# A change to a kernel

A Trainium2 kernel in Tile. Each change is traced through the code before it is run; then its result is given, and at the end why.

## The inputs

From the reference program:

~~~python
D_MODEL = 1024
BATCH = 1
SEQ = 128
DEPTH = 1
DEC_BATCH = 1
DEC_SEQ = 2048
PAST_LEN = 128
GRID_W = 64
D_MIX = D_MODEL
D_CONV = D_MIX // 2
D_MLSTM = D_MIX - D_CONV
N_HEADS = 4
HEAD_DIM = D_MLSTM // N_HEADS
N_GATES = 4 * N_HEADS
D_IN = 3 * D_CONV + 4 * D_MLSTM + N_GATES
D_FF = ((8 * D_MODEL // 3 + 127) // 128) * 128
CHUNK = 128
EPS = 1e-6
kernel_name = 'hymba_conv_mlstm_diffusion_step'
_drawn_inputs = setup_inputs
def setup_inputs(seed: int = 0) -> dict:
    key = jax.random.key(seed)
    ks = jax.random.split(key, 24)
    nrm = lambda k, shape, scale: scale * jax.random.normal(k, shape, jnp.float32)
    forget_bias = jnp.linspace(3.0, 6.0, N_HEADS)
    gate_offset = jnp.zeros((4, N_HEADS), jnp.float32).at[1].set(forget_bias).at[3].set(forget_bias)
    return {
        'x_prompt': nrm(ks[0], (BATCH, SEQ, D_MODEL), 1.0),
        'x_sample': nrm(ks[1], (DEC_BATCH, DEC_SEQ, D_MODEL), 1.0),
        'state_C': nrm(ks[2], (DEC_BATCH, DEPTH, 2, N_HEADS, HEAD_DIM, HEAD_DIM), 0.5),
        'state_n': nrm(ks[3], (DEC_BATCH, DEPTH, 2, N_HEADS, HEAD_DIM), 0.5),
        'state_m': nrm(ks[4], (DEC_BATCH, DEPTH, 2, N_HEADS), 1.0),
        'c': nrm(ks[5], (DEC_BATCH, D_MODEL), 1.0),
        'c_ctx': nrm(ks[6], (D_MODEL,), 1.0),
        'w_mod': nrm(ks[7], (DEPTH, D_MODEL, 6 * D_MODEL), D_MODEL ** -0.5),
        'b_mod': nrm(ks[8], (DEPTH, 6 * D_MODEL), 0.02),
        'norm1': 1.0 + nrm(ks[9], (DEPTH, D_MODEL), 0.02),
        'w_in': nrm(ks[10], (DEPTH, D_MODEL, D_IN), D_MODEL ** -0.5),
        'b_gate': gate_offset + nrm(ks[11], (DEPTH, 4, N_HEADS), 0.1),
        'conv_sc_w': nrm(ks[12], (DEPTH, 3, D_CONV), 3 ** -0.5),
        'conv_sc_b': nrm(ks[13], (DEPTH, D_CONV), 0.02),
        'mh_norm': 1.0 + nrm(ks[14], (DEPTH, D_MLSTM), 0.02),
        'w_out': nrm(ks[15], (DEPTH, D_MIX, D_MODEL), D_MIX ** -0.5),
        'norm2': 1.0 + nrm(ks[16], (DEPTH, D_MODEL), 0.02),
        'w_up': nrm(ks[17], (DEPTH, D_MODEL, 2 * D_FF), D_MODEL ** -0.5),
        'conv_ffn_w': nrm(ks[18], (DEPTH, 3, 2 * D_FF), 3 ** -0.5),
        'conv_ffn_b': nrm(ks[19], (DEPTH, 2 * D_FF), 0.02),
        'w_down': nrm(ks[20], (DEPTH, D_FF, D_MODEL), D_FF ** -0.5),
        'final_norm': 1.0 + nrm(ks[21], (D_MODEL,), 0.02),
    }
def setup_inputs(seed=0):
    import zlib
    import numpy as np
    out = dict(_drawn_inputs(seed))
    spreads = {}
    factors = {'state_C': 8.0,
     'state_n': 8.0,
     'state_m': 8.0,
     'conv_sc_b': 6.361,
     'mh_norm': 8.0,
     'norm2': 5.013,
     'conv_ffn_b': 6.142,
     'final_norm': 2.752}
    for name, (base, spread) in spreads.items():
        noise = np.random.default_rng([zlib.crc32(name.encode()), seed]).standard_normal(out[name].shape)
        drawn = base * np.exp(spread * noise) if base else spread * noise
        out[name] = __import__('jax').numpy.asarray(drawn.astype(out[name].dtype))
    for name, factor in factors.items():
        out[name] = (out[name] * factor).astype(out[name].dtype)
    return out
~~~

## The kernel

This version passes the check below. Parts that the changes do not touch are left out, as marked.

~~~python
from contextlib import ExitStack
from itertools import chain, islice
import numpy as np
import concourse.bass as bass
import concourse.tile as tile
from concourse import mybir
from concourse._compat import with_exitstack
F32 = mybir.dt.float32
F32R = mybir.dt.float32r
AF = mybir.ActivationFunctionType
ALU = mybir.AluOpType
AX = mybir.AxisListType
PSUM = bass.MemoryType.PSUM
DRAM = bass.MemoryType.DRAM
P = 128
D = 1024
KT = 8
NCH = 17
T = NCH * P
NL = 16
H = 4
GW = 64
FT = 22
EPS = 1e-6
QS = 128 ** -0.5
NEG = -1.0e30
WN = 1056
BL = [(i, min(384, T - i)) for i in range(0, T, 384)]
BA = (0, 1, 2)
BB = (3, 4, 5)
def bc(ap, shape):
    return ap.to_broadcast(shape)
def chunks(b):
    t0, n = BL[b]
    return range(t0 // P, (t0 + n) // P)
def spans(t0, t1):
    return [(a, b, v) for a, b, v in ((t0, min(t1, P), 0), (max(t0, P), t1, 1)) if a < b]
@with_exitstack
def hymba_kernel(ctx: ExitStack, tc: tile.TileContext, I, O):
    nc = tc.nc
    V, S, G, PE, Q = nc.vector, nc.scalar, nc.gpsimd, nc.tensor, nc.sync
    dr = ctx.enter_context(tc.tile_pool(name="dr", bufs=1, space=DRAM))
    cst = ctx.enter_context(tc.tile_pool(name="cst", bufs=1))
    hp_ = ctx.enter_context(tc.tile_pool(name="hp", bufs=3))
    wp = ctx.enter_context(tc.tile_pool(name="wp", bufs=4))
    xp = ctx.enter_context(tc.tile_pool(name="xp", bufs=2))
    pa = ctx.enter_context(tc.tile_pool(name="pa", bufs=4, space=PSUM))
    pst = ctx.enter_context(tc.tile_pool(name="pst", bufs=1, space=PSUM))
    kD = dr.tile([H, P, T], F32, name="kD")
    qD = dr.tile([H, P, T], F32, name="qD")
    oD = dr.tile([H, P, T], F32, name="oD")
    vD = dr.tile([NCH, P, H, 129], F32, name="vD")
    sD = dr.tile([2, NL, P, 2, 2, 129], F32, name="sD")
    nD = dr.tile([NCH * H, 2, 2, P], F32, name="nD")
    yD = dr.tile([KT, P, T], F32, name="yD")
    xD = dr.tile([KT, P, T], F32, name="xD")
    eD = dr.tile([2 * FT, P, P], F32, name="eD")
    def const(name, src, shape, pool=cst):
        t = pool.tile(shape, F32, name=name)
        Q.dma_start(t, src)
        return t
    cs = const("cs", I["cc"], [P, KT, 2])
    ident = cst.tile([P, P], F32, name="ident")
    ones = cst.tile([P, P], F32, name="ones")
    V.memset(ones, 1.0)
    mhalf = cst.tile([P, 4], F32, name="mhalf")
    V.memset(mhalf, -0.5)
    csil = cst.tile([P, KT, 2], F32, name="csil")
    S.activation(csil, cs, AF.Silu)
    modT = cst.tile([P, 48, 2], F32, name="modT")
    ab = cst.tile([P, 2, KT, 2], F32, name="ab")
    rc = cst.tile([P, NCH], F32, name="rc")
    bmod = cst.tile([P, 48], F32, name="bmod")
    nrm = cst.tile([P, 3, KT], F32, name="nrm")
    def load_w(src, n=1024):
        st = wp.tile([P, WN], F32, name="wst", bufs=2)
        Q.dma_start(st[:, :n], src)
        wh = wp.tile([P, WN], F32R, name="wh")
        S.activation(wh[:, :n], st[:, :n], AF.Copy)
        wl = wp.tile([P, WN], F32R, name="wl")
        for a in (0, n // 2):
            G.tensor_sub(wl[:, a:a + n // 2], st[:, a:a + n // 2], wh[:, a:a + n // 2].bitcast(F32))
        return wh, wl
    def affine(n, k0, k1):
        s0 = 8 if n == 0 else 32
        V.scalar_tensor_tensor(ab[:, n, k0:k1], modT[:, s0 + k0:s0 + k1, :], 1.0,
                               bc(nrm[:, n, k0:k1, None], [P, k1 - k0, 2]), op0=ALU.add, op1=ALU.mult)
    def inv_rms(ss, n, r):
        nch = (n + P - 1) // P
        ps = pst.tile([P, 512], F32, name="st")
        for i in range(nch):
            w = min(P, n - i * P)
            PE.matmul(ps[:w, i:i + 1], ss[:, i * P:i * P + w], ones[:, 0:1], start=True, stop=True)
        for i0, i1, w in ((0, n // P, P), (n // P, nch, n % P)):
            if i0 < i1 and w:
                V.tensor_scalar(r[:w, i0:i1], ps[:w, i0:i1], 1.0 / D, EPS, op0=ALU.mult, op1=ALU.add)
                G.tensor_tensor(r[:w, i0:i1], r[:w, i0:i1], mhalf[:w, i0:i1], op=ALU.pow)
    def spread(r, n):
        ps = pst.tile([P, 512], F32, name="st")
        for i in range((n + P - 1) // P):
            w = min(P, n - i * P)
            PE.matmul(ps[:, i * P:i * P + w], bc(r[:w, i:i + 1], [w, P]), ident[:w, :w], start=True, stop=True)
        return ps
    def load_x(b, src, pool, name, bufs):
        t0, n = BL[b]
        xt = []
        for kh in range(2):
            x = pool.tile([P, 4, 384], F32, name=name, bufs=bufs)
            Q.dma_start(x[:, :, :n], src[4 * kh:4 * kh + 4, :, t0:t0 + n].rearrange("k p t -> p k t"))
            xt.append(x)
        return xt
    def rcol(b):
        t0, n = BL[b]
        return rc[:, t0 // P:(t0 + n) // P]
    def squares(b, xt):
        n = BL[b][1]
        ss = sqp.tile([P, 384], F32, name="ss")
        for k in range(KT):
            x = xt[k // 4][:, k % 4, :n]
            if k == 0:
                S.activation(ss[:, :n], x, AF.Square)
                continue
            sq = sqp.tile([P, 384], F32, name="sq")
            S.activation(sq[:, :n], x, AF.Square)
            V.tensor_add(ss[:, :n], ss[:, :n], sq[:, :n])
        return ss
    def apply(b, xt, norm):
        t0, n = BL[b]
        rb = spread(rcol(b), n)
        hH = hp_.tile([P, KT, 384], F32R, name="hH")
        hL = hp_.tile([P, KT, 384], F32R, name="hL")
        sh = 0 if norm == 0 else 24
        for k in range(KT):
            x = xt[k // 4][:, k % 4]
            for a, e, v in spans(t0, t0 + n):
                a, e = a - t0, e - t0
                V.scalar_tensor_tensor(x[:, a:e], x[:, a:e], ab[:, norm, k, v:v + 1], rb[:, a:e],
                                       op0=ALU.mult, op1=ALU.mult)
                sv = modT[:, sh + k, v:v + 1]
                if k % 2 == 0:
                    S.activation(hH[:, k, a:e], x[:, a:e], AF.Identity, bias=sv)
                    V.scalar_tensor_tensor(hL[:, k, a:e], x[:, a:e], sv, hH[:, k, a:e].bitcast(F32),
                                           op0=ALU.add, op1=ALU.subtract)
                else:
                    S.activation(x[:, a:e], x[:, a:e], AF.Identity, bias=sv)
                    S.activation(hH[:, k, a:e], x[:, a:e], AF.Copy)
                    G.tensor_sub(hL[:, k, a:e], x[:, a:e], hH[:, k, a:e].bitcast(F32))
        return hH, hL
    def make_h(b, src, norm):
        return apply(b, load_x(b, src, xp, "xt", 2), norm)
    def gemm(w, h, n):
        (wh, wl), (hH, hL) = w, h
        acc = pa.tile([P, 512], F32, name="acc")
        for k in range(KT):
            w_h, w_l = wh[:, k * P:(k + 1) * P], wl[:, k * P:(k + 1) * P]
            PE.matmul(acc[:, :n], w_h, hH[:, k, :n], start=(k == 0), stop=False)
            PE.matmul(acc[:, :n], w_h, hL[:, k, :n], start=False, stop=False)
            PE.matmul(acc[:, :n], w_l, hH[:, k, :n], start=False, stop=(k == KT - 1))
        return acc
    with ExitStack() as ph1:
        sqp = ph1.enter_context(tc.tile_pool(name="sqp", bufs=2))
        rp = ph1.enter_context(tc.tile_pool(name="rp", bufs=4))
        gp = ph1.enter_context(tc.tile_pool(name="gp", bufs=1))
        pm = ph1.enter_context(tc.tile_pool(name="pm", bufs=1, space=PSUM))
        maskN = gp.tile([P, 2, P], F32, name="maskN")
        bgate = gp.tile([P, 16], F32, name="bgate")
        scw = gp.tile([P, 4, 4], F32, name="scw")
        mhn = gp.tile([P, 4], F32, name="mhn")
        gates = gp.tile([P, NCH, 16], F32, name="gates")
        def load_vg(j):
            return [load_w(I["w_vg"][j, kk], WN) for kk in range(2)]
        def vg(blocks, hs, ws):
            for b in blocks:
                hH, hL = hs[b]
                for j in range(2):
                    for c in chunks(b):
                        o = c * P - BL[b][0]
                        acc = pa.tile([P, 512], F32, name="acc")
                        for k in range(KT):
                            w_h, w_l = (x[:, (k % 4) * 264:(k % 4 + 1) * 264] for x in ws[2 * j + k // 4])
                            a_h, a_l = hH[:, k, o:o + P], hL[:, k, o:o + P]
                            PE.matmul(acc[:, :264], a_h, w_h, start=(k == 0), stop=False)
                            PE.matmul(acc[:, :264], a_h, w_l, start=False, stop=False)
                            PE.matmul(acc[:, :264], a_l, w_h, start=False, stop=(k == KT - 1))
                        r = rp.tile([P, 2, 129], F32, name="rv")
                        G.memset(r[:, :, 128:129], 1.0)
                        S.activation(r[:, :, :P], acc[:, :256].rearrange("p (h d) -> p h d", h=2), AF.Copy)
                        Q.dma_start(vD[c][:, 2 * j:2 * j + 2], r)
                        V.tensor_add(gates[:, c, j * 8:(j + 1) * 8], acc[:, 256:264],
                                     bgate[:, j * 8:(j + 1) * 8])
                        yield
        def head(w, b, h, hs, dst, func, scale):
            t0, n = BL[b]
            acc = gemm(w, hs[b], n)
            r = rp.tile([P, 384], F32, name="row")
            S.activation(r[:, :n], acc[:, :n], func, scale=scale)
            Q.dma_start(dst[h][:, t0:t0 + n], r[:, :n])
        def heads(blocks, hs, w0, dst, func, scale, by_block=False):
            if by_block:
                ws = [load_w(I["w_in"][w0 + h]) for h in range(H)]
# ... lines 201 to 210 left out
        def shortconv(blocks, hs):
            for m in range(4):
                wc, wx, wb = (load_w(I["w_in"][o + m]) for o in (4, 8, 0))
                for b in blocks:
                    t0, n = BL[b]
                    acc = gemm(wc, hs[b], n)
                    cr = rp.tile([P, 384], F32, name="cr", bufs=2)
# ... lines 218 to 221 left out
                    yr = rp.tile([P, 384], F32, name="yr", bufs=2)
# ... lines 223 to 236 left out
        def out_proj(grps):
            for grp in grps:
                ys, sss = [], []
                for b in grp:
                    t0, n = BL[b]
                    yH = hp_.tile([P, KT, 384], F32R, name="hH")
                    yL = hp_.tile([P, KT, 384], F32R, name="hL")
                    for kh in range(2):
                        yt = xp.tile([P, 4, 384], F32, name="xt")
                        Q.dma_start(yt[:, :, :n], yD[4 * kh:4 * kh + 4, :, t0:t0 + n].rearrange("k p t -> p k t"))
                        for k in range(4):
                            S.activation(yH[:, 4 * kh + k, :n], yt[:, k, :n], AF.Copy)
                            V.tensor_sub(yL[:, 4 * kh + k, :n], yt[:, k, :n], yH[:, 4 * kh + k, :n].bitcast(F32))
                    ys.append((yH, yL))
                    sss.append(sqp.tile([P, 384], F32, name="ss"))
                for m in range(KT):
                    w = load_w(I["w_out"][m])
                    for b, y, ss in zip(grp, ys, sss):
                        t0, n = BL[b]
                        xr = rp.tile([P, 384], F32, name="row")
                        Q.dma_start(xr[:, :n], I["x"][m][:, t0:t0 + n])
                        acc = gemm(w, y, n)
                        for a, e, v in spans(t0, t0 + n):
# ... lines 260 to 265 left out
                        else:
                            sq = sqp.tile([P, 384], F32, name="sq")
# ... lines 268 to 270 left out
                for b, ss in zip(grp, sss):
                    inv_rms(ss, BL[b][1], rcol(b))
        def run(g, side=None, every=1):
            for i, _ in enumerate(g):
                if side and i % every == 0:
                    next(side, None)
        hs = {}
        with tc.tile_pool(name="start", bufs=1) as stp:
            def mod_pe(mt):
                st = stp.tile([P, 1024], F32, name="wm", bufs=5)
                Q.dma_start(st, I["w_mod"][mt])
                ps = pa.tile([P, 512], F32, name="acc")
                for k in range(KT):
                    PE.matmul(ps[:, :P], st[:, k * P:(k + 1) * P], bc(csil[:, k, None, :], [P, 64, 2]),
                              start=(k == 0), stop=(k == KT - 1))
                V.tensor_scalar(modT[:, mt, :], ps[:, :2], bmod[:, mt:mt + 1], None, op0=ALU.add)
            def mods(k0, k1):
                for k in range(k0, k1):
                    mod_pe(8 + k)
                    mod_pe(k)
                    affine(0, k, k + 1)
            Q.dma_start(bmod, I["b_mod"])
            Q.dma_start(nrm, I["norms"])
            Q.dma_start(ident, I["ident"])
            ws = load_vg(0)
            mods(0, 2)
            xs = {3: load_x(3, I["x"], xp, "xt", 2)}
            ss = squares(3, xs[3])
            mods(2, 5)
            inv_rms(ss, 384, rcol(3))
            mods(5, 8)
            hs[3] = apply(3, xs[3], 0)
            ws += load_vg(1)
            Q.dma_start(bgate, I["b_gate"].to_broadcast([P, 16]))
            Q.dma_start(scw, I["conv_sc_w"])
            Q.dma_start(mhn, I["mh_norm"])
            Q.dma_start(maskN, I["maskN"])
            cB = stp.tile([P, 2, 1024], F32, name="cB")
            Q.dma_start(cB.rearrange("p v f -> p (v f)"), I["cr"].to_broadcast([P, 2048]))
            S.activation(cB, cB, AF.Silu)
            def mod_dve():
                for mt in range(16, 48):
                    st = stp.tile([P, 1024], F32, name="wm", bufs=5)
                    Q.dma_start(st, I["w_modr"][mt - 16])
                    t = stp.tile([P, 2], F32, name="mt", bufs=2)
                    for v in range(2):
                        jk = pm.tile([P, 2, 512], F32, name="y")
                        V.scalar_tensor_tensor(jk.rearrange("p a b -> p (a b)"), st, 1.0, cB[:, v], op0=ALU.mult, op1=ALU.mult,
                                               accum_out=t[:, v:v + 1])
                    V.tensor_scalar(modT[:, mt, :], t, bmod[:, mt:mt + 1], None, op0=ALU.add)
                    if mt == 39:
                        affine(1, 0, KT)
                    yield
            def prep(b):
                xs[b] = load_x(b, I["x"], stp, "xs", 4)
                ss = squares(b, xs[b])
                yield
                inv_rms(ss, BL[b][1], rcol(b))
                yield
                hs[b] = apply(b, xs[b], 0)
                yield
            def first_stats():
                for b in BA:
                    ss = squares(b, load_x(b, I["x"], xp, "xt", 2))
                    yield
                    inv_rms(ss, BL[b][1], rcol(b))
                    yield
            side = chain(first_stats(), mod_dve())
            run(vg((3,), hs, ws), prep(4), 2)
            run(vg((4,), hs, ws), prep(5), 2)
            run(vg((5,), hs, ws))
            run(heads(BB, hs, 16, kD, AF.Copy, 1.0), side, 2)
            run(heads(BB, hs, 12, qD, AF.Copy, QS), side, 2)
            run(shortconv(BB, hs), side)
            run(side)
# ... lines 346 to 349 left out
        ml = ph1.enter_context(tc.tile_pool(name="ml", bufs=1))
        WG, EM, AC = range(3)
        def row_scans(ls, ir, groups, m_in, dst):
            b = gt.tile([P, P], F32, name="rb")
            a = gt.tile([P, P], F32, name="ra")
            am = gt.tile([P, P], F32, name="rm")
            e = gt.tile([P, 2], F32, name="re")
# ... lines 357 to 367 left out
            dec = gt.tile([P, 2], F32, name="rd")
            nl = gt.tile([P, 2], F32, name="rl")
# ... lines 370 to 374 left out
            o = gt.tile([P, 3, P], F32, name="ro")
            wi = gt.tile([P, P], F32, name="rw")
# ... lines 377 to 388 left out
        def gate_phase():
            ic = gt.tile([P, 136], F32, name="ic")
            fc = gt.tile([P, 136], F32, name="fc")
# ... lines 392 to 396 left out
            e = gt.tile([P, 136], F32, name="fe")
# ... lines 398 to 402 left out
            ls = gt.tile([P, P], F32, name="ls")
            ir = gt.tile([P, P], F32, name="ir")
            for t, o in ((fc, ls), (ic, ir)):
                ps = pm.tile([P, 512], F32, name="S")
                PE.transpose(ps[:, :P], t[:, :P], ident)
                V.tensor_copy(o, ps[:, :P])
            sm0 = gt.tile([1, 8], F32, name="sm0")
            Q.dma_start(sm0, I["state_m"])
            def lat_m(e):
                yield
                ps = pm.tile([P, 512], F32, name="S")
                for i in range(2):
                    PE.matmul(ps[0:1, i * P:(i + 1) * P], e[:, i:i + 1], ident, start=True, stop=True)
                er = gt.tile([1, 2, 2, NL, H], F32, name="er")
                V.tensor_copy(er.rearrange("o a d c h -> o (a d c h)"), ps[0:1, :256])
                mi = gt.tile([1, 2, NL, H], F32, name="mi")
# ... lines 419 to 429 left out
                ps = pm.tile([P, 512], F32, name="S")
                PE.matmul(ps[:, 0:1], mi.rearrange("o d c h -> o (d c h)"), ones[0:1, 0:1],
                          start=True, stop=True)
                mc = gt.tile([P, 1], F32, name="mc")
# ... lines 434 to 437 left out
            cols = ml.tile([P, 3, P], F32, name="cols")
            ps = pm.tile([P, 512], F32, name="S")
# ... lines 440 to 442 left out
            ps = pm.tile([P, 512], F32, name="S")
            PE.matmul(ps[:, :P], bc(dec[:, 0:1], [P, P]), ident, start=True, stop=True)
            decB = ml.tile([P, P], F32, name="decB")
            V.tensor_copy(decB, ps[:, :P])
            ls2 = gt.tile([64, P], F32, name="ls2")
            ir2 = gt.tile([64, P], F32, name="ir2")
            zc = gt.tile([P, 1], F32, name="zc")
            V.memset(zc, 0.0)
            def ctx_m(e):
                return zc
                yield
            for t, oo in ((fc, ls2), (ic, ir2)):
                ps = pm.tile([P, 512], F32, name="S")
                for d in range(2):
                    PE.matmul(ps[32 * d:32 * d + 4, d * P:(d + 1) * P], t[:, 128 + 4 * d:132 + 4 * d],
                              ident, start=True, stop=True)
                for d in range(2):
                    V.tensor_copy(oo[32 * d:32 * d + 4], ps[32 * d:32 * d + 4, d * P:(d + 1) * P])
            o2, _, nl2 = yield from row_scans(ls2, ir2, [(0, 4), (32, 36)], ctx_m, nD[:H])
            yield
            colc = ml.tile([P, 3, 8], F32, name="colc")
            for d in range(2):
                ps = pm.tile([P, 2, 512], F32, name="y")
                Q.dma_start(O["m"][d, :, None], nl2[32 * d:32 * d + 4, 1:2])
                for i in range(3):
                    PE.matmul(ps[:, d, 4 * i:4 * i + 4], o2[32 * d:32 * d + 4, i],
                              ident[32 * d:32 * d + 4, 32 * d:32 * d + 4], start=True, stop=True)
                V.tensor_copy(colc[:, :, 4 * d:4 * d + 4], ps[:, d, :12].rearrange("p (i h) -> p i h", h=4))
            return cols, colc, decB
        def colsel(cols, kind, c, hp):
            a = cols[:, kind].rearrange("p (d r) -> p d r", d=2)
            return a[:, :, c * 4 + 2 * hp:c * 4 + 2 * hp + 2].rearrange("p d h -> p h d")
        def load2(pool, name, src, c, hp):
            t = pool.tile([P, 2, P], F32, name=name, bufs=3)
            Q.dma_start(t, src[2 * hp:2 * hp + 2, :, c * P:(c + 1) * P].rearrange("h p t -> p h t"))
            return t
        def load_v(c, hp):
            v2 = ml.tile([P, 2, 129], F32, name="v2", bufs=4)
            Q.dma_start(v2, vD[c][:, 2 * hp:2 * hp + 2])
            return v2
        class Sums:
            def __init__(self, c, hp):
                self.c, self.hp = c, hp
            def load(self):
                self.k2, self.v2 = load2(ml, "k2", kD, self.c + 1, self.hp), load_v(self.c + 1, self.hp)
            def first(self):
                c, hp = self.c, self.hp
                wg = colsel(colc if c < 0 else cols, WG, max(c, 0), hp)
                ps = pm.tile([P, 512], F32, name="S")
                for h in range(2):
                    PE.transpose(ps[:, h * P:(h + 1) * P], self.k2[:, h], ident)
                self.kT = ml.tile([P, 256], F32, name="kT", bufs=2)
                S.activation(self.kT, ps[:, :256], AF.Copy)
                self.vw = ml.tile([P, 2, 2, 129], F32, name="vw", bufs=2)
                V.tensor_tensor(self.vw, bc(self.v2[:, :, None, :], [P, 2, 2, 129]),
                                bc(wg[:, :, :, None], [P, 2, 2, 129]), op=ALU.mult)
            def second(self):
                c, hp = self.c, self.hp
                pk = pm.tile([P, 2, 512], F32, name="y")
                for h in range(2):
                    PE.matmul(pk[:, h, :258], self.kT[:, h * P:(h + 1) * P],
                              self.vw[:, h].rearrange("p d n -> p (d n)"), start=True, stop=True)
                if c < 0:
                    so = ml.tile([P, 2, 2, 129], F32, name="sb", bufs=4)
                    S.activation(so.rearrange("p h d n -> p h (d n)"), pk[:, :, :258], AF.Copy)
                    Q.dma_start(O["s"][:, 2 * hp:2 * hp + 2], so)
                    return
                sb = sbs[hp]
                S.activation(sb[:, :, 0, :], pk[:, :, :129], AF.Copy)
                if c:
                    nsb = ml.tile([P, 2, 2, 129], F32, name="sb", bufs=4)
                    for h in range(2):
                        r = 64 + c * 4 + 2 * hp + h
                        V.scalar_tensor_tensor(nsb[:, h, 1, :], sb[:, h, 1, :], decB[:, r:r + 1],
                                               pk[:, h, 129:258], op0=ALU.mult, op1=ALU.add)
                    sbs[hp] = nsb
                Q.dma_start(sD[hp, c], sb)
            def third(self):
                pass
        class Mix:
            def __init__(self, c, hp):
                self.c, self.hp = c, hp
                self.cols = colc if c < 0 else cols
            def load(self):
                c, hp = self.c, self.hp
                self.k2, self.v2 = load2(ml, "k2", kD, c + 1, hp), load_v(c + 1, hp)
                self.q2 = load2(mb, "q2", qD, c + 1, hp)
                self.R = mb.tile([P, 2, 2, 2, P], F32, name="R", bufs=3)
                r0 = (c + 1) * H + 2 * hp
                Q.dma_start(self.R.rearrange("p h k d t -> p (h k d t)"),
                            nD[r0:r0 + 2].rearrange("h k d t -> (h k d t)")[None, :].to_broadcast([P, 1024]))
                if c >= 0:
                    self.sb = ml.tile([P, 2, 2, 129], F32, name="sb", bufs=4)
                    Q.dma_start(self.sb, sD[hp, c])
            def first(self):
                c, hp, R = self.c, self.hp, self.R
                W = R[:, :, 0]
                psS = pm.tile([P, 512], F32, name="S")
# ... lines 541 to 547 left out
                if c >= 0:
                    self.qs = mb.tile([P, 2, 2, P], F32, name="qs", bufs=2)
                    V.tensor_tensor(self.qs, R[:, :, 1], bc(self.q2[:, :, None, :], [P, 2, 2, P]), op=ALU.mult)
                V.tensor_tensor(W, bc(psS[:, :256].rearrange("p (h t) -> p h t", h=2)[:, :, None, :],
                                      [P, 2, 2, P]), W, op=ALU.mult)
            def second(self):
                c, hp, sf = self.c, self.hp, sfs[self.hp]
                self.o2 = load2(mb, "o2", oD, c + 1, hp)
                y = pm.tile([P, 2, 512], F32, name="y")
                for h in range(2):
                    for d in range(2):
                        o = y[:, h, d * 129:(d + 1) * 129]
                        if c >= 0:
                            PE.matmul(o, self.qs[:, h, d], sf[:, h] if d == 0 else self.sb[:, h, 1],
                                      start=True, stop=False)
                        PE.matmul(o, self.R[:, h, 0, d], self.v2[:, h], start=c < 0, stop=True)
                if 0 <= c < NL - 1:
                    for h in range(2):
                        r = c * 4 + 2 * hp + h
                        V.scalar_tensor_tensor(sf[:, h], sf[:, h], decB[:, r:r + 1], self.sb[:, h, 0],
                                               op0=ALU.mult, op1=ALU.add)
                yv = y[:, :, :258].rearrange("p h (d n) -> p h d n", d=2)
                den = mb.tile([P, 2, 2], F32, name="den", bufs=2)
                V.tensor_tensor(den, yv[:, :, :, 128], colsel(self.cols, EM, max(c, 0), hp), op=ALU.max)
                V.scalar_tensor_tensor(den, yv[:, :, :, 128], -1.0, den, op0=ALU.mult, op1=ALU.max)
                V.reciprocal(den, den)
                hv = self.hv = mb.tile([P, 2, P], F32, name="hv", bufs=3)
                ss = mb.tile([P, 2], F32, name="hss", bufs=2)
                sj = mb.tile([P, P], F32, name="sj", bufs=2)
                for h in range(2):
                    S.activation(hv[:, h], yv[:, h, 0, :P], AF.Copy, scale=den[:, h, 0:1])
                    V.scalar_tensor_tensor(hv[:, h], yv[:, h, 1, :P], den[:, h, 1:2], hv[:, h],
                                           op0=ALU.mult, op1=ALU.add)
                    S.activation(sj, hv[:, h], AF.Square, accum_out=ss[:, h:h + 1])
                V.tensor_scalar(ss, ss, 1.0 / P, EPS, op0=ALU.mult, op1=ALU.add)
                G.tensor_tensor(ss, ss, mhalf[:, :2], op=ALU.pow)
                for h in range(2):
                    S.activation(hv[:, h], hv[:, h], AF.Copy, scale=ss[:, h:h + 1])
            def third(self):
                c, hp, o2 = self.c, self.hp, self.o2
                psT = pst.tile([P, 512], F32, name="st")
                for h in range(2):
                    PE.transpose(psT[:, h * P:(h + 1) * P], self.hv[:, h], ident)
                for h in range(2):
                    V.scalar_tensor_tensor(o2[:, h], psT[:, h * P:(h + 1) * P], mhn[:, 2 * hp + h:2 * hp + h + 1], o2[:, h],
                                           op0=ALU.mult, op1=ALU.mult)
                t0 = (c + 1) * P
                Q.dma_start(yD[4 + 2 * hp:6 + 2 * hp, :, t0:t0 + P].rearrange("h d t -> d h t"), o2)
# ... lines 596 to 610 left out
        with tc.tile_pool(name="gt", bufs=1) as gt:
# ... lines 612 to 622 left out
        mb = ph1.enter_context(tc.tile_pool(name="mb", bufs=1))
        sbs, sfs = [], []
        for hp in range(2):
            sb = ml.tile([P, 2, 2, 129], F32, name="sb", bufs=4)
            Q.dma_start(sb[:, :, 1, :], I["state"][:, 1, 2 * hp:2 * hp + 2, :])
            sbs.append(sb)
            sf = mb.tile([P, 2, 129], F32, name=f"sf{hp}")
# ... lines 630 to 636 left out
        last = out_proj(((4, 5),))
# ... lines 638 to 641 left out
    NU = 1088
    with ExitStack() as ph3:
        ff = ph3.enter_context(tc.tile_pool(name="ff", bufs=2))
        pd = ph3.enter_context(tc.tile_pool(name="pd", bufs=3, space=PSUM))
        class Half:
            def __init__(self, hf):
                self.hf, self.blocks, self.g0 = hf, (BA, BB)[hf], hf * NU
                self.hs, self.xa = {}, None
            def load_xa(self):
                self.xa = ff.tile([P, KT, NU], F32, name="xa", bufs=1)
                for m in range(KT):
                    Q.dma_start(self.xa[:, m], xD[m][:, self.g0:self.g0 + NU])
            def up(self, mts):
                ws = [load_w(I["w_up"][mt]) for mt in mts]
                raws = [ff.tile([P, 1152], F32, name="raw") for mt in mts]
# ... lines 657 to 672 left out
            def conv(self, mt, raw):
                t = ff.tile([P, NU], F32, name="tt")
# ... lines 675 to 677 left out
                def tap(o, i, w):
                    V.scalar_tensor_tensor(o, i, w, o, op0=ALU.mult, op1=ALU.add)
# ... lines 680 to 688 left out
            def raws(self, j):
                if j:
                    return [self.up((mt,))[0] for mt in (j, FT + j)]
                return self.up((j, FT + j))
            def glu(self, j, raws=None):
                ta, tg = (self.conv(mt, raw) for mt, raw in zip((j, FT + j), raws or self.raws(j)))
                S.activation(tg, tg, AF.Silu)
                V.tensor_mul(ta, ta, tg)
                uH = ff.tile([P, NU], F32R, name="uH", bufs=3)
                uL = ff.tile([P, NU], F32R, name="uL", bufs=3)
                S.activation(uH, ta, AF.Copy)
                V.tensor_sub(uL, ta, uH.bitcast(F32))
                return uH, uL
            def down(self, js, us, last=False):
                xa, g0 = self.xa, self.g0
                ws = [load_w(I["w_down"][j]) for j in js]
                end = len(js) - 1
                fins = []
                def finish(o, n, fin):
                    r = xp.tile([P, 4], F32, name="fr")
                    V.tensor_add(fin[:, 2, :n], fin[:, 2, :n], fin[:, 3, :n])
                    inv_rms(fin[:, 2], n, r)
                    rb = spread(r, n)
                    for m in range(KT):
                        V.scalar_tensor_tensor(xa[:, m, o:o + n], xa[:, m, o:o + n], nrm[:, 2, m:m + 1],
                                               rb[:, :n], op0=ALU.mult, op1=ALU.mult)
                        Q.dma_start(O["y"][m][:, g0 + o:g0 + o + n], xa[:, m, o:o + n])
                for o, n in ((0, 384), (384, 352), (736, 352)):
                    fin = xp.tile([P, 4, 384], F32, name="xt") if last else None
                    for m in range(KT):
                        acc = pd.tile([P, 512], F32, name="dn")
                        mm = slice(m * P, (m + 1) * P)
                        for i, ((wh, wl), (uH, uL)) in enumerate(zip(ws, us)):
                            PE.matmul(acc[:, :n], wh[:, mm], uH[:, o:o + n], start=(i == 0), stop=False)
                            PE.matmul(acc[:, :n], wh[:, mm], uL[:, o:o + n], start=False, stop=False)
                            PE.matmul(acc[:, :n], wl[:, mm], uH[:, o:o + n], start=False, stop=(i == end))
                        for a, e, v in spans(g0 + o, g0 + o + n):
                            a, e = a - g0, e - g0
                            gate = modT[:, 40 + m, v:v + 1]
                            if self.hf and end == 0 and m % 2:
                                tmp = xp.tile([P, 4, 384], F32, name="xt")[:, 0, :e - a]
                                S.activation(tmp, acc[:, a - o:e - o], AF.Copy, scale=gate)
                                G.tensor_add(xa[:, m, a:e], xa[:, m, a:e], tmp)
                            else:
                                V.scalar_tensor_tensor(xa[:, m, a:e], acc[:, a - o:e - o], gate, xa[:, m, a:e],
                                                       op0=ALU.mult, op1=ALU.add)
                        if last:
                            p = m % 2
                            q = fin[:, p + 2 if m < 2 else p, :n]
                            S.activation(q, xa[:, m, o:o + n], AF.Square)
                            if m > 1:
                                (G if p else V).tensor_add(fin[:, p + 2, :n], fin[:, p + 2, :n], q)
                    if last:
                        if fins:
                            finish(*fins.pop())
                        fins.append((o, n, fin))
                if last:
                    finish(*fins.pop())
        def halves(h0):
            due = None
            for hf in range(2):
                t = Half(hf)
                t.hs[t.blocks[0]] = h0
                u = [t.glu(0)]
                if due:
                    due()
                t.load_xa()
                t.down((0,), u)
                for j in range(1, 19, 2):
                    u = [t.glu(j), t.glu(j + 1)]
                    t.down((j, j + 1), u)
                u = [t.glu(19), t.glu(20)]
                r = t.raws(21)
                if hf:
                    u.append(t.glu(21, r))
                    t.down((19,), u[:1])
                else:
                    t.down((19,), u[:1])
                    h0 = make_h(BB[0], xD, 1)
                    u.append(t.glu(21, r))
                due = lambda t=t, u=u: t.down((20, 21), u[1:], last=True)
            due()
        halves(h0)
_SHAPES = {"y": (KT, P, T), "s": (P, H, 2, 129), "m": (2, H)}
def _layout(x_prompt, x_sample, state_C, state_n, state_m, c, c_ctx, w_mod, b_mod, norm1, w_in, b_gate,
            conv_sc_w, conv_sc_b, mh_norm, w_out, norm2, w_up, conv_ffn_w, conv_ffn_b, w_down, final_norm):
    def tiles(w):
        n = w.shape[1] // P
        return w.reshape(KT, P, n, P).transpose(2, 1, 0, 3).reshape(n, P, KT * P)
    def cols(*a):
        return np.stack([v.reshape(-1, P).T for v in a], -1)
    w = w_in[0]
# ... lines 781 to 808 left out
def kernel(**inputs):
# ... lines 810 to 814 left out
    ins = {k[3:]: nc.dram_tensor(k, a.shape, mybir.dt.from_np(a.dtype), kind="ExternalInput").ap()
           for k, a in arrays.items()}
    outs = {k: nc.dram_tensor(f"out_{k}", s, F32, kind="ExternalOutput").ap() for k, s in _SHAPES.items()}
# ... lines 818 to 830 left out
~~~

## The check

Each version is built for the chip and then run in the instruction-level simulator with its race detector on. The run must end, and the outputs must be finite and agree with the reference within bounds. A version can fail by a data race, a semaphore race, a deadlock, NaN or inf, wrong values, a read of memory that it has not written, or a refusal by the build. The simulator fills memory that was never written with NaN and refuses most reads of bytes that still belong to an earlier tile. Tile gives a tile its slot at its first write; tiles of one tag take their slots in the order in which the code first writes them, while other ready work may be reordered; a deadlock over slots is found when the kernel is built. The race detector takes semaphore waits and drains, with what follows from them, as order. Queue order serves between TensorE's matmuls and transposes, except in the row-tile case below; on another engine it does not order a compute instruction's write after an earlier compute instruction's read, whatever the distance. It also counts as data races, when nothing orders them, two engines on one PSUM bank and 32-partition quadrant, reads included; two matmuls from different row tiles of one tiling mode into one bank and quadrant; and two Pool instructions in which different Q7 cores both read or both write the same 16 partitions, the cores being counted from each operand's start partition. A wait on an engine's compute instruction covers its earlier compute instructions. Most reads of SBUF or PSUM bytes last written under another tensor's name are refused, padding included.

## Change 1, to the kernel above

~~~diff
--- before.py
+++ after.py
@@ -104,9 +104,9 @@
     def load_x(b, src, pool, name, bufs):
         t0, n = BL[b]
         xt = []
-        for kh in range(2):
-            x = pool.tile([P, 4, 384], F32, name=name, bufs=bufs)
-            Q.dma_start(x[:, :, :n], src[4 * kh:4 * kh + 4, :, t0:t0 + n].rearrange("k p t -> p k t"))
+        for k in range(0, KT, 2):
+            x = pool.tile([P, 2, 384], F32, name=name, bufs=bufs)
+            Q.dma_start(x[:, :, :n], src[k:k + 2, :, t0:t0 + n].rearrange("k p t -> p k t"))
             xt.append(x)
         return xt
     def rcol(b):
@@ -116,7 +116,7 @@
         n = BL[b][1]
         ss = sqp.tile([P, 384], F32, name="ss")
         for k in range(KT):
-            x = xt[k // 4][:, k % 4, :n]
+            x = xt[k // 2][:, k % 2, :n]
             if k == 0:
                 S.activation(ss[:, :n], x, AF.Square)
                 continue
@@ -131,7 +131,7 @@
         hL = hp_.tile([P, KT, 384], F32R, name="hL")
         sh = 0 if norm == 0 else 24
         for k in range(KT):
-            x = xt[k // 4][:, k % 4]
+            x = xt[k // 2][:, k % 2]
             for a, e, v in spans(t0, t0 + n):
                 a, e = a - t0, e - t0
                 V.scalar_tensor_tensor(x[:, a:e], x[:, a:e], ab[:, norm, k, v:v + 1], rb[:, a:e],
@@ -147,7 +147,7 @@
                     G.tensor_sub(hL[:, k, a:e], x[:, a:e], hH[:, k, a:e].bitcast(F32))
         return hH, hL
     def make_h(b, src, norm):
-        return apply(b, load_x(b, src, xp, "xt", 2), norm)
+        return apply(b, load_x(b, src, xp, "xt", 4), norm)
     def gemm(w, h, n):
         (wh, wl), (hH, hL) = w, h
         acc = pa.tile([P, 512], F32, name="acc")
@@ -241,12 +241,11 @@
                     t0, n = BL[b]
                     yH = hp_.tile([P, KT, 384], F32R, name="hH")
                     yL = hp_.tile([P, KT, 384], F32R, name="hL")
-                    for kh in range(2):
-                        yt = xp.tile([P, 4, 384], F32, name="xt")
-                        Q.dma_start(yt[:, :, :n], yD[4 * kh:4 * kh + 4, :, t0:t0 + n].rearrange("k p t -> p k t"))
-                        for k in range(4):
-                            S.activation(yH[:, 4 * kh + k, :n], yt[:, k, :n], AF.Copy)
-                            V.tensor_sub(yL[:, 4 * kh + k, :n], yt[:, k, :n], yH[:, 4 * kh + k, :n].bitcast(F32))
+                    yt = load_x(b, yD, xp, "xt", 4)
+                    for k in range(KT):
+                        y = yt[k // 2][:, k % 2, :n]
+                        S.activation(yH[:, k, :n], y, AF.Copy)
+                        V.tensor_sub(yL[:, k, :n], y, yH[:, k, :n].bitcast(F32))
                     ys.append((yH, yL))
                     sss.append(sqp.tile([P, 384], F32, name="ss"))
                 for m in range(KT):
@@ -277,7 +276,7 @@
         hs = {}
         with tc.tile_pool(name="start", bufs=1) as stp:
             def mod_pe(mt):
-                st = stp.tile([P, 1024], F32, name="wm", bufs=5)
+                st = stp.tile([P, 1024], F32, name="wm", bufs=4)
                 Q.dma_start(st, I["w_mod"][mt])
                 ps = pa.tile([P, 512], F32, name="acc")
                 for k in range(KT):
@@ -290,39 +289,43 @@
                     mod_pe(k)
                     affine(0, k, k + 1)
             Q.dma_start(bmod, I["b_mod"])
+            mod_pe(8)
             Q.dma_start(nrm, I["norms"])
+            mod_pe(0)
+            affine(0, 0, 1)
             Q.dma_start(ident, I["ident"])
+            mods(1, 2)
+            xs = {3: load_x(3, I["x"], xp, "xt", 4)}
+            ss = squares(3, xs[3])
+            mods(2, 4)
             ws = load_vg(0)
-            mods(0, 2)
-            xs = {3: load_x(3, I["x"], xp, "xt", 2)}
-            ss = squares(3, xs[3])
-            mods(2, 5)
             inv_rms(ss, 384, rcol(3))
-            mods(5, 8)
+            mods(4, 8)
             hs[3] = apply(3, xs[3], 0)
             ws += load_vg(1)
             Q.dma_start(bgate, I["b_gate"].to_broadcast([P, 16]))
-            Q.dma_start(scw, I["conv_sc_w"])
-            Q.dma_start(mhn, I["mh_norm"])
-            Q.dma_start(maskN, I["maskN"])
             cB = stp.tile([P, 2, 1024], F32, name="cB")
-            Q.dma_start(cB.rearrange("p v f -> p (v f)"), I["cr"].to_broadcast([P, 2048]))
-            S.activation(cB, cB, AF.Silu)
+            def late():
+                Q.dma_start(scw, I["conv_sc_w"])
+                Q.dma_start(mhn, I["mh_norm"])
+                Q.dma_start(maskN, I["maskN"])
+                Q.dma_start(cB.rearrange("p v f -> p (v f)"), I["cr"].to_broadcast([P, 2048]))
+                S.activation(cB, cB, AF.Silu)
             def mod_dve():
                 for mt in range(16, 48):
-                    st = stp.tile([P, 1024], F32, name="wm", bufs=5)
+                    st = stp.tile([P, 1024], F32, name="wm", bufs=4)
                     Q.dma_start(st, I["w_modr"][mt - 16])
                     t = stp.tile([P, 2], F32, name="mt", bufs=2)
                     for v in range(2):
-                        jk = pm.tile([P, 2, 512], F32, name="y")
-                        V.scalar_tensor_tensor(jk.rearrange("p a b -> p (a b)"), st, 1.0, cB[:, v], op0=ALU.mult, op1=ALU.mult,
+                        jk = stp.tile([P, 1024], F32, name="jk")
+                        V.scalar_tensor_tensor(jk, st, 1.0, cB[:, v], op0=ALU.mult, op1=ALU.mult,
                                                accum_out=t[:, v:v + 1])
                     V.tensor_scalar(modT[:, mt, :], t, bmod[:, mt:mt + 1], None, op0=ALU.add)
                     if mt == 39:
                         affine(1, 0, KT)
                     yield
             def prep(b):
-                xs[b] = load_x(b, I["x"], stp, "xs", 4)
+                xs[b] = load_x(b, I["x"], stp, "xs", 8)
                 ss = squares(b, xs[b])
                 yield
                 inv_rms(ss, BL[b][1], rcol(b))
@@ -331,10 +334,11 @@
                 yield
             def first_stats():
                 for b in BA:
-                    ss = squares(b, load_x(b, I["x"], xp, "xt", 2))
+                    ss = squares(b, load_x(b, I["x"], xp, "xt", 4))
                     yield
                     inv_rms(ss, BL[b][1], rcol(b))
                     yield
+            late()
             side = chain(first_stats(), mod_dve())
             run(vg((3,), hs, ws), prep(4), 2)
             run(vg((4,), hs, ws), prep(5), 2)
@@ -462,12 +466,12 @@
             yield
             colc = ml.tile([P, 3, 8], F32, name="colc")
             for d in range(2):
-                ps = pm.tile([P, 2, 512], F32, name="y")
+                ps = pm.tile([P, 512], F32, name=f"y{d}")
                 Q.dma_start(O["m"][d, :, None], nl2[32 * d:32 * d + 4, 1:2])
                 for i in range(3):
-                    PE.matmul(ps[:, d, 4 * i:4 * i + 4], o2[32 * d:32 * d + 4, i],
+                    PE.matmul(ps[:, 4 * i:4 * i + 4], o2[32 * d:32 * d + 4, i],
                               ident[32 * d:32 * d + 4, 32 * d:32 * d + 4], start=True, stop=True)
-                V.tensor_copy(colc[:, :, 4 * d:4 * d + 4], ps[:, d, :12].rearrange("p (i h) -> p i h", h=4))
+                V.tensor_copy(colc[:, :, 4 * d:4 * d + 4], ps[:, :12].rearrange("p (i h) -> p i h", h=4))
             return cols, colc, decB
         def colsel(cols, kind, c, hp):
             a = cols[:, kind].rearrange("p (d r) -> p d r", d=2)
@@ -498,23 +502,25 @@
                                 bc(wg[:, :, :, None], [P, 2, 2, 129]), op=ALU.mult)
             def second(self):
                 c, hp = self.c, self.hp
-                pk = pm.tile([P, 2, 512], F32, name="y")
-                for h in range(2):
-                    PE.matmul(pk[:, h, :258], self.kT[:, h * P:(h + 1) * P],
+                pk = [pm.tile([P, 512], F32, name=f"y{h}") for h in range(2)]
+                for h in range(2):
+                    PE.matmul(pk[h][:, :258], self.kT[:, h * P:(h + 1) * P],
                               self.vw[:, h].rearrange("p d n -> p (d n)"), start=True, stop=True)
                 if c < 0:
                     so = ml.tile([P, 2, 2, 129], F32, name="sb", bufs=4)
-                    S.activation(so.rearrange("p h d n -> p h (d n)"), pk[:, :, :258], AF.Copy)
+                    for h in range(2):
+                        S.activation(so[:, h].rearrange("p d n -> p (d n)"), pk[h][:, :258], AF.Copy)
                     Q.dma_start(O["s"][:, 2 * hp:2 * hp + 2], so)
                     return
                 sb = sbs[hp]
-                S.activation(sb[:, :, 0, :], pk[:, :, :129], AF.Copy)
+                for h in range(2):
+                    S.activation(sb[:, h, 0, :], pk[h][:, :129], AF.Copy)
                 if c:
                     nsb = ml.tile([P, 2, 2, 129], F32, name="sb", bufs=4)
                     for h in range(2):
                         r = 64 + c * 4 + 2 * hp + h
                         V.scalar_tensor_tensor(nsb[:, h, 1, :], sb[:, h, 1, :], decB[:, r:r + 1],
-                                               pk[:, h, 129:258], op0=ALU.mult, op1=ALU.add)
+                                               pk[h][:, 129:258], op0=ALU.mult, op1=ALU.add)
                     sbs[hp] = nsb
                 Q.dma_start(sD[hp, c], sb)
             def third(self):
@@ -553,10 +559,10 @@
             def second(self):
                 c, hp, sf = self.c, self.hp, sfs[self.hp]
                 self.o2 = load2(mb, "o2", oD, c + 1, hp)
-                y = pm.tile([P, 2, 512], F32, name="y")
+                ys = [pm.tile([P, 512], F32, name=f"y{h}") for h in range(2)]
                 for h in range(2):
                     for d in range(2):
-                        o = y[:, h, d * 129:(d + 1) * 129]
+                        o = ys[h][:, d * 129:(d + 1) * 129]
                         if c >= 0:
                             PE.matmul(o, self.qs[:, h, d], sf[:, h] if d == 0 else self.sb[:, h, 1],
                                       start=True, stop=False)
@@ -566,18 +572,18 @@
                         r = c * 4 + 2 * hp + h
                         V.scalar_tensor_tensor(sf[:, h], sf[:, h], decB[:, r:r + 1], self.sb[:, h, 0],
                                                op0=ALU.mult, op1=ALU.add)
-                yv = y[:, :, :258].rearrange("p h (d n) -> p h d n", d=2)
-                den = mb.tile([P, 2, 2], F32, name="den", bufs=2)
-                V.tensor_tensor(den, yv[:, :, :, 128], colsel(self.cols, EM, max(c, 0), hp), op=ALU.max)
-                V.scalar_tensor_tensor(den, yv[:, :, :, 128], -1.0, den, op0=ALU.mult, op1=ALU.max)
-                V.reciprocal(den, den)
+                em = colsel(self.cols, EM, max(c, 0), hp)
                 hv = self.hv = mb.tile([P, 2, P], F32, name="hv", bufs=3)
                 ss = mb.tile([P, 2], F32, name="hss", bufs=2)
                 sj = mb.tile([P, P], F32, name="sj", bufs=2)
                 for h in range(2):
-                    S.activation(hv[:, h], yv[:, h, 0, :P], AF.Copy, scale=den[:, h, 0:1])
-                    V.scalar_tensor_tensor(hv[:, h], yv[:, h, 1, :P], den[:, h, 1:2], hv[:, h],
-                                           op0=ALU.mult, op1=ALU.add)
+                    y = ys[h][:, :258].rearrange("p (d n) -> p d n", d=2)
+                    den = mb.tile([P, 2], F32, name="den", bufs=4)
+                    V.tensor_tensor(den, y[:, :, 128], em[:, h], op=ALU.max)
+                    V.scalar_tensor_tensor(den, y[:, :, 128], -1.0, den, op0=ALU.mult, op1=ALU.max)
+                    V.reciprocal(den, den)
+                    S.activation(hv[:, h], y[:, 0, :P], AF.Copy, scale=den[:, 0:1])
+                    V.scalar_tensor_tensor(hv[:, h], y[:, 1, :P], den[:, 1:2], hv[:, h], op0=ALU.mult, op1=ALU.add)
                     S.activation(sj, hv[:, h], AF.Square, accum_out=ss[:, h:h + 1])
                 V.tensor_scalar(ss, ss, 1.0 / P, EPS, op0=ALU.mult, op1=ALU.add)
                 G.tensor_tensor(ss, ss, mhalf[:, :2], op=ALU.pow)
@@ -704,17 +710,23 @@
                 ws = [load_w(I["w_down"][j]) for j in js]
                 end = len(js) - 1
                 fins = []
-                def finish(o, n, fin):
+                def finish(o, n, sums):
                     r = xp.tile([P, 4], F32, name="fr")
-                    V.tensor_add(fin[:, 2, :n], fin[:, 2, :n], fin[:, 3, :n])
-                    inv_rms(fin[:, 2], n, r)
+                    V.tensor_add(sums[:, 0, :n], sums[:, 0, :n], sums[:, 1, :n])
+                    inv_rms(sums[:, 0], n, r)
                     rb = spread(r, n)
-                    for m in range(KT):
-                        V.scalar_tensor_tensor(xa[:, m, o:o + n], xa[:, m, o:o + n], nrm[:, 2, m:m + 1],
-                                               rb[:, :n], op0=ALU.mult, op1=ALU.mult)
-                        Q.dma_start(O["y"][m][:, g0 + o:g0 + o + n], xa[:, m, o:o + n])
-                for o, n in ((0, 384), (384, 352), (736, 352)):
-                    fin = xp.tile([P, 4, 384], F32, name="xt") if last else None
+                    S.activation(sums[:, 1, :n], rb[:, :n], AF.Copy)
+                    for m in (5, 6, 0, 1, 7, 2, 3, 4):
+                        x = xa[:, m, o:o + n]
+                        if m < 5:
+                            V.scalar_tensor_tensor(x, x, nrm[:, 2, m:m + 1], rb[:, :n], op0=ALU.mult, op1=ALU.mult)
+                        else:
+                            S.activation(x, x, AF.Copy, scale=nrm[:, 2, m:m + 1])
+                            G.tensor_mul(x, x, sums[:, 1, :n])
+                        Q.dma_start(O["y"][m][:, g0 + o:g0 + o + n], x)
+                for o, n in ((0, 384), (384, 384), (768, 320)):
+                    if last:
+                        sums, tmps = (xp.tile([P, 2, 384], F32, name="xt", bufs=4) for _ in range(2))
                     for m in range(KT):
                         acc = pd.tile([P, 512], F32, name="dn")
                         mm = slice(m * P, (m + 1) * P)
@@ -726,7 +738,7 @@
                             a, e = a - g0, e - g0
                             gate = modT[:, 40 + m, v:v + 1]
                             if self.hf and end == 0 and m % 2:
-                                tmp = xp.tile([P, 4, 384], F32, name="xt")[:, 0, :e - a]
+                                tmp = xp.tile([P, 2, 384], F32, name="xt", bufs=4)[:, 0, :e - a]
                                 S.activation(tmp, acc[:, a - o:e - o], AF.Copy, scale=gate)
                                 G.tensor_add(xa[:, m, a:e], xa[:, m, a:e], tmp)
                             else:
@@ -734,14 +746,14 @@
                                                        op0=ALU.mult, op1=ALU.add)
                         if last:
                             p = m % 2
-                            q = fin[:, p + 2 if m < 2 else p, :n]
+                            q = (sums if m < 2 else tmps)[:, p, :n]
                             S.activation(q, xa[:, m, o:o + n], AF.Square)
                             if m > 1:
-                                (G if p else V).tensor_add(fin[:, p + 2, :n], fin[:, p + 2, :n], q)
+                                (G if p else V).tensor_add(sums[:, p, :n], sums[:, p, :n], q)
                     if last:
                         if fins:
                             finish(*fins.pop())
-                        fins.append((o, n, fin))
+                        fins.append((o, n, sums))
                 if last:
                     finish(*fins.pop())
         def halves(h0):
~~~

### Trace

1. The hunks in order.
 - `load_x`: four tiles `[P, 2, 384]` replace two `[P, 4, 384]`; `squares` and `apply` index `xt[k // 2][:, k % 2]`; `make_h` passes bufs 4.
 - `out_proj`: yD comes in through `load_x`, tag "xt".
 - Start: "wm" bufs 5 to 4; the mod tiles, `ident`, `load_vg(0)` and `inv_rms` are reordered.
 - `late()` holds the scw, mhn, maskN and cB loads. `jk` moves from PSUM "y" to SBUF in `stp`. "xs" bufs 8, `first_stats` bufs 4.
 - `colc`, `Sums.second`, `Mix.second`: the two-bank "y" becomes tags "y0" and "y1"; `den` is made per head with bufs 4.
 - `down`/`finish`: `sums` and `tmps` replace `fin`; spans become 384, 384, 320; m of 5 and above is scaled on S and G.

2. `load_x`: do the tiles cover what is read? k runs 0, 2, 4, 6, so tile k/2 holds rows k and k+1. For row 0 the read is tile 0, column 0; row 3 is tile 1, column 1; row 7 is tile 3, column 1. Block 5 has n = 256: the DMA fills `[:, :, :256]`, `squares` reads `:n`, and `apply` runs over `spans(1920, 2176)`, offsets 0 to 256. No unwritten column is read.

3. "xt" slots: can four deadlock? One `load_x` takes four, and its consumers (`squares`, `apply`, the out_proj splits) come before the next use of the tag in the printed code. `xs[3]` holds four until `apply(3, ...)`; `first_stats` loads afterwards. `out_proj` on (4, 5) takes four for block 4, splits them into hH/hL, then four for block 5. The inner `y` is later rebound by `for b, y, ss in zip(...)`, while `ys` already holds the pairs. "xs" takes 4 + 4 = 8. Bytes: 4 × 3072 = 2 × 6144, and 8 × 3072 = 4 × 6144, so neither pool grows. Lines in `out_proj` and `up` are left out.

4. Start order: does anything read before its write? `mod_pe(8)` needs `csil` (computed above) and `bmod` (DMA one line before). `affine(0, 0, 1)` reads modT 8 and nrm; both are written earlier. `mods(1, 2)`, `mods(2, 4)`, `mods(4, 8)` complete k = 0 to 7 before `apply(3, ...)`, which reads ab and modT 0 to 7. `inv_rms` needs only `ones`, `mhalf` and `ss`. `ident` is loaded before the first `spread`. `load_vg(0)` and `load_vg(1)` use four wh and four wl slots, their bufs.

5. `late()`: it runs before `side` is built and before any generator is advanced, so cB is loaded and put through Silu before `mod_dve` reads it; scw, mhn and maskN are written before phase users. bgate stays outside, ahead of `vg`. Calling it after its definition closes the Python side.

6. `jk` in SBUF: out, `st` and `cB[:, v]` are 128-partition SBUF tiles, all starting at partition 0, so the quadrant hang named in the Trainium skill's VectorE page does not arise. `jk` has one slot and only V writes it; Tile tracks the write-after-write and the release. One wm tile of 4096 bytes is removed and `jk` of 4096 is added: no growth.

7. PSUM: banks in phase 1 are pa 4, pst 1, pm "S" 1, "y0" 1, "y1" 1, eight in all; before, "y" took two. Every printed user of "y" is converted. The partly omitted functions (gate_phase, row_scans, lat_m, first, weave) do not settle whether another exists, and nothing printed says so.

8. `colc`: d = 0 uses row tile 0 into "y0", d = 1 uses row tile 32 into "y1". Do two row tiles meet in one bank? The tiles have separate slots of one bank each, so no. The copy reads `ps[:, :12]`, which the three matmuls write on all 128 partitions (M = 128, N = 4 each).

9. `Sums.second`: `pk[h][:, :258]` gets one matmul. S reads `:129` and V reads `129:258` of the same bank. Could S and V collide? Tile serializes any same-bank pair of two engines within a tensor, which is the ordering the Trainium skill's PSUM page demands. `sb[:, h, 0, :]` for h = 0, 1 covers the old write; `so` is covered by 258 per head.

10. `Mix.second`: the d = 0 group stops before d = 1 starts, in the one bank of head h; the second start clears bits, not data, so d = 0's sum stays. For c < 0 each is a single start-and-stop matmul. `em` is [P, h, d], so `em[:, h]` is [P, 2]; `y[:, :, 128]` is [P, 2] with step 129; den is [P, 2]. Each V instruction has one PSUM input. `den[:, 0:1]` scales on S and `den[:, 1:2]` on V, the old mapping. Two den tiles per call with four slots give no wait cycle. den's growth is tens of bytes.

11. y0/y1 order: the writes come y0, y1, then the next call y0, y1. Each next first write needs only the earlier call's readers, which stand before it in code. No tile of one call is held for a later one.

12. `down` spans: 384 + 384 + 320 = 1088 = NU. In the third span `inv_rms` has nch = 3 and w = 64: the matmul writes `ps[:64, 2:3]`, `tensor_scalar` and pow work on `r[:64, 2:3]`. `spread` then uses `r[:64, 2:3]` with `ident[:64, :64]`, K = 64, writing columns 256 to 320. Does K = 64 beside K = 128 form two row tiles of one mode? The K = 64 matmul is the only one of its mode in that tile and sits at row 0; the pair differs in mode.

13. `sums`/`tmps`: m = 0 writes `sums[:, 0]`, m = 1 writes `sums[:, 1]`; m = 2 writes `tmps[:, 0]` and V adds; m = 7 writes `tmps[:, 1]` and G adds. All `:n` columns are written before they are read. Slots: span 0 takes two and span 1 takes two, then `finish` of span 0 is issued; span 2's `sums` takes span 0's slot, whose last readers precede it. When `last` is false neither name is touched. `tmp` takes one slot with `e - a` at most 384.

14. `finish`: is `sums[:, 1]` overwritten too early? V first adds it into `sums[:, 0]`, then S writes rb over it; Tile orders the write after the read. S and V read rb in one "st" bank, again serialized within the tensor. For m = 5, 6, 7 S multiplies x by nrm, then G multiplies by the SBUF copy, so GpSimd never sees PSUM. All G operands start at partition 0, so each Q7 core keeps its own partitions. The order (5, 6, 0, 1, 7, 2, 3, 4) names every m once, and each DMA follows its own x. The math is x · nrm · rb either way.

15. Weighing: no printed line leads to a failure. The riskiest new access is S and V sharing the `rb` bank in `finish` while S overwrites `sums[:, 1]`; Tile's tracking of `S.activation(sums[:, 1, :n], rb[:, :n], AF.Copy)` closes it. What remains is an unprinted user of "y" or "xt". The forecast is that the version passes.

Verdict before the run: it passes the check (chance of passing: 87 in 100).

### Result

The version passed the check.

## Why change 1 passed

A near version read memory that it had not written, or went out of bounds:

~~~text
RuntimeError: Attempt to read data for sbuf tensor bmod_96 (id: 14) accessed memory that's uninitialized
~~~

From that version to this one:

~~~diff
--- before.py
+++ after.py
@@ -289,6 +289,6 @@
                     mod_pe(k)
                     affine(0, k, k + 1)
+            Q.dma_start(bmod, I["b_mod"])
             mod_pe(8)
-            Q.dma_start(bmod, I["b_mod"])
             Q.dma_start(nrm, I["norms"])
             mod_pe(0)
~~~

One place that could break was the new start-up order. `mod_pe(8)` now runs ahead of the `nrm` and `ident` loads, and its last instruction, `V.tensor_scalar(modT[:, mt, :], ps[:, :2], bmod[:, mt:mt + 1], None, op0=ALU.add)`, reads column 8 of `bmod`. What keeps it right is that `Q.dma_start(bmod, I["b_mod"])` stands before that call. Tile derives the wait from traced accesses, so a write traced earlier makes the read wait for the DMA.

The near version put the call first and the load after it. No earlier write of `bmod` existed then for the read to depend on. Its run stopped with an uninitialized read of `bmod_96`, and the only lines that differ are those two. The rule, that most reads of never-written memory are refused, comes from the check and its message.

The same ordering holds for the neighbours: `nrm` is loaded before `affine(0, 0, 1)`, `ident` before the first `spread`, and `late()` loads `cB` before `mod_dve` is advanced. Elsewhere, the four-tile `load_x` keeps the byte total, the "y0" and "y1" tags keep two banks, and `tmps` and `sums` are filled before they are added. The simulator pass says nothing about timing or results on a chip.

The trace in hindsight. Step 4 decided it: "`mod_pe(8)` needs `csil` (computed above) and `bmod` (DMA one line before)" is the order that the near version reverses. Step 15 nevertheless named the shared `rb` bank in `finish` as the riskiest access, while the near run shows that the `bmod` order was a thin margin too. Recounts agree: 4 × 3072 = 2 × 6144 bytes for "xt", eight PSUM banks, and 384 + 384 + 320 = 1088. Steps 3 and 7 left open whether unprinted lines use "xt" or "y" in a conflicting way; the pass settles that for the build and the simulator.

To carry over. When a change hoists the first call of a helper among start-up loads, list every constant tile the helper reads, its bias column included, and check that each load is written in the code before the call, since Tile can only make a read wait for a write already traced.
